# A change to a kernel

A Trainium2 kernel in raw Bass. Each change is traced through the code before it is run; then its result is given, and at the end why.

## The inputs

From the reference program:

~~~python
D_MODEL = 2048
BATCH = 1
SEQ = 256
DEPTH = 1
BRANCH_W = D_MODEL // 2
N_BRANCH = 3
RW_HEAD = 64
RW_HEADS = BRANCH_W // RW_HEAD
RW_DECAY_RANK = 64
RW_AAA_RANK = 64
RW_LN_EPS = 64e-5
RW_COLS = 4 * BRANCH_W + RW_DECAY_RANK + RW_AAA_RANK
SSD_HEAD = 64
SSD_HEADS = BRANCH_W // SSD_HEAD
SSD_GROUPS = 4
SSD_STATE = 128
SSD_CONV = 4
SSD_CHUNK = 128
SSD_XBC = BRANCH_W + 2 * SSD_GROUPS * SSD_STATE
SSD_COLS = BRANCH_W + SSD_XBC + SSD_HEADS
SSD_NORM_EPS = 1e-5
SC_CONV = 3
SC_COLS = 4 * BRANCH_W
GATE_COLS = N_BRANCH * D_MODEL
IN_COLS = RW_COLS + SSD_COLS + SC_COLS + GATE_COLS
NORM_EPS = 1e-6
kernel_name = "hybrid_rwkv7_mamba2_shortconv_gated_merge"
_drawn_inputs = setup_inputs
def setup_inputs(seed: int = 0) -> dict:
    key = jax.random.key(seed)
    ks = jax.random.split(key, 24)
    f32 = jnp.float32
    nrm = lambda k, shape, s: jax.random.normal(k, shape, f32) * s
    dt0 = jnp.exp(jax.random.uniform(ks[14], (DEPTH, SSD_HEADS), f32) * (np.log(0.1) - np.log(0.001)) + np.log(0.001))
    return {
        'x': nrm(ks[0], (BATCH, SEQ, D_MODEL), 1.0),
        'norm_w': 1.0 + nrm(ks[1], (DEPTH, D_MODEL), 0.05),
        'w_in': nrm(ks[2], (DEPTH, D_MODEL, IN_COLS), D_MODEL ** -0.5),
        'rw_mu': jax.random.uniform(ks[3], (DEPTH, RW_COLS), f32),
        'rw_w0': jax.random.uniform(ks[4], (DEPTH, BRANCH_W), f32, -6.0, 1.0),
        'rw_w2': nrm(ks[5], (DEPTH, RW_DECAY_RANK, BRANCH_W), 0.5 * RW_DECAY_RANK ** -0.5),
        'rw_a0': nrm(ks[6], (DEPTH, BRANCH_W), 0.5),
        'rw_a2': nrm(ks[7], (DEPTH, RW_AAA_RANK, BRANCH_W), 0.5 * RW_AAA_RANK ** -0.5),
        'rw_kk': 0.85 + nrm(ks[8], (DEPTH, BRANCH_W), 0.05),
        'rw_ka': 1.0 + nrm(ks[9], (DEPTH, BRANCH_W), 0.05),
        'rw_rk': nrm(ks[10], (DEPTH, RW_HEADS, RW_HEAD), 0.1),
        'rw_ln_w': 1.0 + nrm(ks[11], (DEPTH, BRANCH_W), 0.05),
        'rw_ln_b': nrm(ks[12], (DEPTH, BRANCH_W), 0.01),
        'ssd_conv_w': nrm(ks[13], (DEPTH, SSD_CONV, SSD_XBC), SSD_CONV ** -0.5),
        'ssd_conv_b': nrm(ks[15], (DEPTH, SSD_XBC), 0.01),
        'ssd_dt_bias': dt0 + jnp.log(-jnp.expm1(-dt0)),
        'ssd_a_log': jnp.log(jax.random.uniform(ks[16], (DEPTH, SSD_HEADS), f32, 1.0, 16.0)),
        'ssd_d': 1.0 + nrm(ks[17], (DEPTH, SSD_HEADS), 0.1),
        'ssd_norm_w': 1.0 + nrm(ks[18], (DEPTH, BRANCH_W), 0.05),
        'sc_conv_w': nrm(ks[19], (DEPTH, SC_CONV, BRANCH_W), SC_CONV ** -0.5),
        'w_branch': nrm(ks[20], (DEPTH, N_BRANCH, BRANCH_W, D_MODEL), BRANCH_W ** -0.5),
        'w_out': nrm(ks[21], (DEPTH, D_MODEL, D_MODEL), D_MODEL ** -0.5),
        'final_norm_w': 1.0 + nrm(ks[22], (D_MODEL,), 0.05),
    }
def setup_inputs(seed=0):
    import zlib
    import numpy as np
    out = dict(_drawn_inputs(seed))
    spreads = {}
    factors = {'rw_w2': 8.0,
     'rw_kk': 28.144,
     'rw_ka': 4.437,
     'rw_ln_w': 5.436,
     'rw_ln_b': 41.175,
     'ssd_conv_b': 8.0,
     'ssd_d': 2.846,
     'ssd_norm_w': 3.939}
    for name, (base, spread) in spreads.items():
        noise = np.random.default_rng([zlib.crc32(name.encode()), seed]).standard_normal(out[name].shape)
        drawn = base * np.exp(spread * noise) if base else spread * noise
        out[name] = __import__('jax').numpy.asarray(drawn.astype(out[name].dtype))
    for name, factor in factors.items():
        out[name] = (out[name] * factor).astype(out[name].dtype)
    return out
~~~

## The kernel

This version passes the check below. Parts that the changes do not touch are left out, as marked.

~~~python
from contextlib import ExitStack
import numpy as np
import concourse.bass as bass
from concourse import mybir
F32 = mybir.dt.float32
F32R = mybir.dt.float32r
ALU = mybir.AluOpType
ACT = mybir.ActivationFunctionType
AX = mybir.AxisListType
P = 128
D = 2048
T = 256
W = 1024
KT = D // P
# ... lines 15 to 23 left out
RING = 4
KC = 4
CW = 256
OW = 512
OUT_BANK = (2, 0, 2, 0)
X_BANK = (4, 5, 6, 7, 0, 1)
BLK = 16
CL = 64
NC = T // CL
CPB = P // CL
# ... lines 34 to 38 left out
PRE = PRE_STRIPS * 4
ITER = 20
LAST = 12
MAIN_END = PRE + 7 * ITER + LAST
GATES = 12
GATE_Q = 8
# ... lines 45 to 53 left out
V_P1 = 18
# ... lines 55 to 57 left out
def build_program(nc, x, norm_w, w_in, rw_mu, rw_w0, rw_w2, rw_a0, rw_a2, rw_kk, rw_ka, rw_rk, rw_ln_w, rw_ln_b,
# ... lines 59 to 61 left out
    with ctx:
        def sb(name, shape, dt=F32):
            return ctx.enter_context(nc.sbuf_tensor(name, shape, dt))
        def sem(name):
            return ctx.enter_context(nc.semaphore(name))
        raw = sb("raw", [P, RING, KC, CW])
        whi = sb("whi", [P, RING, KC, CW], F32R)
        wlo = sb("wlo", [P, RING, KC, CW], F32R)
# ... lines 70 to 72 left out
        hlo = sb("hlo", [P, KT, T], F32R)
        ohi = sb("ohi", [P, CT, T], F32R)
        olo = sb("olo", [P, CT, T], F32R)
        o = sb("o", [P, 2, CT, T])
        xtok = o[:, :, :, :].rearrange("p b j t -> p b (j t)")
        work = sb("work", [P, 4096])
# ... lines 79 to 85 stand in the diff
        def lot(a, n=1):
            return lots[:, a, :] if n == 1 else lots[:, a:a + n, :]
        def flat(a, n):
            return lots[:, a:a + n, :].rearrange("p a t -> p (a t)")
# ... lines 90 to 95 left out
        nm = flat(9, 2).rearrange("p (b c e n) -> p b c e n", b=2, e=2, c=CPB)
# ... lines 97 to 106 left out
        xx = flat(26, 2)
        xx4 = xx.rearrange("p (b a n) -> p b a n", b=2, a=4)
        yz = flat(26, 2).rearrange("p (q n) -> p q n", q=4)
        tx = lot(28).rearrange("p (q w n) -> p q w n", q=4, w=2)
        p1 = lot(29)[:, 0:P].rearrange("p (q n) -> p q n", q=4)
# ... lines 112 to 147 left out
        eps3 = sb("eps3", [P, 3])
        lorat = sb("lorat", [P, 2, P])
        lr = sb("lr", [P, T])
        rowst = sb("rowst", [P, 24])
# ... lines 152 to 159 stand in the diff
        xp = sb("xp", [P, 3 + T])
        scm = sb("scm", [P, NG, 384])
        dtc = sb("dtc", [16, 4])
        acs = sb("acs", [16, T])
        acb = sb("acb", [P, 2, T])
        dat = sb("dat", [P, 2, 2, 16])
        acs_d = nc.dram_tensor("acs_rows", (CT, 2 * T), F32, kind="Internal").ap()
        ps = ctx.enter_context(nc.psum_tensor("ps", [P, 8, 512], F32))
# ... lines 168 to 173 stand in the diff
                (A0, rw_a0.rearrange(by_tile, c=P)), (KK, rw_kk.rearrange(by_tile, c=P)),
                (KA, rw_ka.rearrange(by_tile, c=P)), (RK, rw_rk.rearrange("a (r e) c -> (a r) (e c)", e=2)),
                (LNW, rw_ln_w.rearrange(by_tile, c=P)), (LNB, rw_ln_b.rearrange(by_tile, c=P)),
                (NW, norm_w.rearrange(by_tile, c=P)), (SNW, ssd_norm_w.rearrange(by_tile, c=P)),
                (CVW, ssd_conv_w.rearrange("a k (r c) -> (a k r) c", c=P)),
                (CVB, ssd_conv_b.rearrange(by_tile, c=P)),
                (SCW, sc_conv_w.rearrange("a k (r c) -> (a k r) c", c=P))]
        x_in, prm_in, lora_in, dtp_in, dsk_in = (sem(n) for n in ("x_in", "prm_in", "lora_in", "dtp_in", "dsk_in"))
        first_x_in = [sem(f"first_x_in{b}") for b in range(3)]
# ... lines 183 to 194 stand in the diff
        s = {n: sem(n) for n in names.split()}
        block = ctx.enter_context(nc.Block())
        @block.sync
        def _(sp):
# ... lines 199 to 201 left out
            for h in range(2):
                half = slice(h * 1024, h * 1024 + 1024)
                sp.dma_start(xtok[:, 1, half], x[0, P:2 * P, half]).then_inc(first_x_in[1 + h], 16)
            def slot_free(c):
                sp.wait_ge(lo_done, c - (RING - 1))
            def strip(c, cols, widths=(P, P), first=False, quarters=range(4)):
                for q in quarters:
                    if not first:
                        slot_free(c + q)
                    for at, c0, w in ((0, cols[0], widths[0]), (P, cols[1], widths[1])):
                        src = w_in[0, q * KC * P:(q + 1) * KC * P, bass.ds(c0, w)].rearrange("(k p) c -> p k c", p=P)
                        sp.dma_start(raw[:, q, :, at:at + w], src).then_inc(raw_in[q], 16)
            def block_chunk(c, slot, src):
                slot_free(c)
                for k in (1, 0):
                    sp.dma_start(raw_o[:, slot, k, :], src(k)).then_inc(raw_in[slot], 16)
# ... lines 218 to 227 left out
            sp.wait_ge(s["const_z"], 2)
# ... lines 229 to 237 left out
            def main(j, last):
# ... lines 239 to 242 left out
                for q in range(4):
                    if q % 2 == 0:
                        strip(c + 8, cols, quarters=range(q // 2, q // 2 + 1))
                        sp.wait_ge(s["ad_ok"], j * 2 + q // 2 + 1)
                    sp.dma_start(sol_n[8 * q:8 * q + 8, :, :], ad[:, q, :]).then_inc(s["n_in"], 16)
# ... lines 248 to 251 left out
                sp.wait_ge(s["sol_tr"], j + 1)
                for q in range(2):
                    sp.dma_start(tb[:, q, :, :], sol_2[8 * q:8 * q + 8, :, :, :]).then_inc(s["t_in"], 16)
# ... lines 255 to 264 left out
            for n in range(3):
                br = 2 - n
                base = MAIN_END + n * 4 * GATES
                with sp.Fori(0, 4) as i:
                    for y in range(GATES):
                        def src(k):
                            if y < GATE_Q:
                                return w_in[0, (2 * y + k) * P:(2 * y + k + 1) * P, bass.ds(i * OW + (GATE0 + br * D), OW)]
                            kt = 2 * (y - GATE_Q) + k
# ... lines 274 to 299 left out
        def _(pool):
            gp = nc.gpsimd
# ... lines 302 to 306 left out
            gp.memset(eps3[:, 2:3], 1e-5).then_inc(s["const_z"], 1)
            pool.wait_ge(s["const_z"], 1)
# ... lines 309 to 317 left out
            gp.affine_select(out=h1, in_=h1, compare_op=ALU.is_ge, fill=0.0, base=0,
                             pattern=[[-64, 2], [0, 64]], channel_multiplier=1).then_inc(s["const_z"], 1)
            pool.wait_ge(s["const_z"], 2)
            for m, n in ((mask4[:, 0, :], CPB), (mask4[:, 1, :], CPB), (m16s[:], 8), (m16b, 8)):
                v = m.rearrange("p (b u) -> p b u", b=n)
                gp.affine_select(out=v, in_=v, compare_op=ALU.is_ge, fill=0.0, base=0,
                                 pattern=[[-(P // n), n], [0, P // n]], channel_multiplier=1).then_inc(s["const_b"], 1)
            pool.wait_ge(s["const_b"], 4)
# ... lines 326 to 330 left out
            gp.memset(restart[:].rearrange("p (c u) -> p c u", u=CL)[:, :, 0:1], 0.0).then_inc(s["const_m"], 1)
            def kk_square(j):
                pool.wait_ge(s["kk_ok"], j + 1)
                gp.tensor_tensor(ksq, kk, kk, ALU.mult).then_inc(s["kk_sq"], 1)
            def kk_unit(j):
                pool.wait_ge(s["kk_rin"], j + 1)
                gp.tensor_tensor(kh, kk, krin, ALU.mult).then_inc(s["kh_ok"], 1)
                pool.wait_ge(s["cum"], j + 1)
                gp.tensor_tensor(lp, ls, sga[:, 0, :], ALU.subtract).then_inc(s["cum_prev"], 1)
            def main(j, last):
                pool.wait_ge(s["kh_ok"], j + 1)
                gp.tensor_tensor(bv, kh, sga[:, 1, :], ALU.mult).then_inc(s["bv_ok"], 1)
                pool.wait_ge(tile_out, j * ITER_TILES + PRE_TILES + 6)
                gp.tensor_tensor(scx[:, 2:2 + T], scb[:, 1, :], scb[:, 2, :], ALU.mult).then_inc(s["sc_cx"], 1)
                pool.wait_ge(s["yc_ok"], j + 1)
                gp.tensor_tensor(ysq, yc, yc, ALU.mult).then_inc(s["ysq_ok"], 1)
                if not last:
# ... lines 348 to 356 stand in the diff
                main(j, False)
            main(CT - 1, True)
            pool.wait_ge(s["ob_ok"], CT)
            pool.wait_ge(s["oa_ok"], CT)
            for j in range(CT):
                last = gp.tensor_tensor(sqs[:, j, :], o[:, 1, j, :], o[:, 1, j, :], ALU.mult)
            last.then_inc(s["sq_ok"], 1)
        @block.scalar
        def _(act):
# ... lines 366 to 368 left out
            act.wait_ge(s["const_z"], 1)
            sc.activation(rowst[:, 6:7], eps3[:, 0:1], ACT.Sqrt)
            act.wait_ge(first_x_in[0], 16)
            sc.activation(work[:, 0:D], xtok[:, 0, :], ACT.Square, accum_out=rowst[:, 0:1]).then_inc(s["x_sq"], 1)
            act.wait_ge(s["const_z"], 2)
            act.wait_ge(s["x_sq"], 1)
            sc.activation(rowst[:, 2:3], rowst[:, 0:1], ACT.Sqrt, scale=1.0 / D, bias=eps3[:, 0:1]).then_inc(s["x_rt"], 1)
            for h in range(2):
                act.wait_ge(first_x_in[1 + h], 16)
                sc.activation(work[:, D + h * 1024:D + h * 1024 + 1024], xtok[:, 1, h * 1024:h * 1024 + 1024], ACT.Square,
                              accum_out=rowst[:, 1 + 7 * h:2 + 7 * h]).then_inc(s["x_sq"], 1)
                if h == 0:
                    act.wait_ge(s["x_sq"], 2)
                    sc.activation(rowst[:, 9:10], rowst[:, 1:2], ACT.Identity, scale=1.0 / D, bias=eps3[:, 0:1]
                                  ).then_inc(s["x_sq"], 1)
            act.wait_ge(s["x_sq"], 4)
            sc.activation(rowst[:, 3:4], rowst[:, 8:9], ACT.Sqrt, scale=1.0 / D, bias=rowst[:, 9:10]).then_inc(s["x_rt"], 1)
            def split_hi(c, slot, use, width=CW, first=False):
                act.wait_ge(raw_in[slot], use * 32)
                if not first:
                    act.wait_ge(chunk_used, c - (RING - 1))
                sc.activation(whi[:, slot, :, 0:width], raw[:, slot, :, 0:width], ACT.Copy).then_inc(hi_done, 1)
            split_hi(0, 0, 1, P + 16, first=True)
            act.wait_ge(s["prm_t"], 1)
            sc.activation(prm[:, 0:ROWS0], ps[:, 3, 0:ROWS0], ACT.Copy)
            sc.activation(prm[:, P:P + ROWS1], ps[:, 3, P:P + ROWS1], ACT.Copy).then_inc(s["prm_ok"], 1)
            act.wait_ge(s["prm_ok"], 1)
# ... lines 396 to 409 left out
            for k in range(KT):
                act.wait_ge(s["x_tr"], k + 1)
                sc.activation(hhi[:, k, :], ps[:, X_BANK[k % 6], 0:T], ACT.Copy,
                              scale=prm[:, NW + k:NW + k + 1]).then_inc(s["h_hi"], 1)
                if k in (3, 7, 11):
                    split_hi(1 + k // 4, 1 + k // 4, 1, P + 16, first=True)
            act.wait_ge(s["prm_d"], 1)
# ... lines 417 to 424 left out
            for c in range(PRE):
# ... lines 426 to 434 left out
                if c == 26:
                    act.wait_ge(s["dt_tr"], 1)
                    sc.activation(dat[:].rearrange("p w b h -> p (w b h)"), E[:, 0:64], ACT.Copy).then_inc(s["dat_ok"], 1)
                if c == 4:
                    act.wait_ge(s["const_m"], 1)
                    proj(0, 0, 2, pq[:, 0, 1:1 + T])
                    sc.activation(qq[:, 0, :], ps[:, 2, 0:T], ACT.Copy, scale=omm[:, 32:33]).then_inc(tile_out, 1)
# ... lines 442 to 452 left out
                if c == 24:
                    act.wait_ge(s["ranks_sh"], 1)
                    sc.activation(lr[0:64, :], lshift[0:64, :], ACT.Tanh)
                    sc.activation(lr[64:128, :], lshift[64:128, :], ACT.Copy).then_inc(s["lr_ok"], 1)
# ... lines 457 to 465 left out
            def gate_split(n, i, y):
                base = MAIN_END + n * 4 * GATES
# ... lines 468 to 478 left out
            def main(j, last):
                base = PRE + j * ITER
# ... lines 481 to 484 left out
                for t in range(2 * (LAST + GATES) if last else SLOTS):
# ... lines 486 to 500 left out
                    if t == 26:
                        act.wait_ge(s["shifted"], j * 4 + 4)
                        sc.activation(s2g, sh[:, 3, :], ACT.Tanh, scale=0.5).then_inc(s["g_th"], 1)
                    if t == 4:
                        act.wait_ge(s["tr_kb"], j + 1)
                        sc.activation(kdbd.rearrange("p b w n -> p b (w n)"), ps[:, 6:8, 0:T], ACT.Copy
                                      ).then_inc(s["kdbd_ok"], 1)
                    if t == 6:
# ... lines 509 to 512 left out
                        sc.activation(xx4[:, :, 0:4:3, :].rearrange("p b e n -> p e b n"), by_head(ps[:, 6:8, T + P:2 * T]),
                                      ACT.Copy).then_inc(s["vt_ok"], 1)
                    if t == 8:
                        proj(strip0, 0, BANKS[0], xp[:, 3:3 + T]).then_inc(tile_out, 1)
                        proj(strip0, 1, BANKS[0] + 1, zp[:, 0, :])
                        sc.activation(zp[:, 1, :], ps[:, BANKS[0] + 1, 0:T], ACT.Tanh, scale=0.5).then_inc(tile_out, 1)
# ... lines 519 to 528 left out
                    if t == V_XT + 1:
                        act.wait_ge(s["x_tr2"], j + 1)
                        sc.activation(xst.rearrange("p b n -> p (b n)"), E[:, 0:T], ACT.Copy,
                                      scale=0.5).then_inc(s["xst_ok"], 1)
                    if t == 16:
                        proj(strip0 + 1, 0, BANKS[1], scb[:, 0, :]).then_inc(tile_out, 1)
                        proj(strip0 + 1, 1, BANKS[1] + 1, scb[:, 1, :]).then_inc(tile_out, 1)
                    if t == 15:
                        act.wait_ge(s["sol_tr"], j + 1)
                        for q in range(2, 4):
                            act.dma_start(tb[:, q, :, :], sol_2[8 * q:8 * q + 8, :, :, :]).then_inc(s["t_in"], 16)
                    if t == V_P1 + 1:
                        act.wait_ge(s["xv_mm"], j + 1)
# ... lines 542 to 559 stand in the diff
                        act.wait_ge(s["uw_mm"], j + 1)
                        sc.activation(uw.rearrange("p (e b) n -> p e (b n)", e=2), ps[:, 4:6, 0:T], ACT.Copy).then_inc(s["uw_ok"], 1)
                    if t == 23:
                        proj(strip0 + 2, 0, BANKS[2], scb[:, 2, :]).then_inc(tile_out, 1)
                    if t == V_P1 + 5:
                        act.wait_ge(s["yz_mm"], j + 1)
                        sc.activation(yz.rearrange("p q (c n) -> p c q n", c=CPB),
                                      ps[:, 4:6, 0:T].rearrange("p c (q n) -> p c q n", q=4), ACT.Copy).then_inc(s["yz_ok"], 1)
                    if t == 24:
                        proj(strip0 + 2, 1, BANKS[2] + 1, scb[:, 3, :])
                        sc.activation(scc, ps[:, BANKS[2] + 1, 0:T], ACT.Tanh, scale=0.5).then_inc(tile_out, 1)
                        if t // 2 < nchunks:
                            split(t // 2 + AHEAD)
                    if t == 28:
                        act.wait_ge(s["sc_f"], j + 1)
                        sc.activation(ohi[:, bass.ds(j, 1), :], scf.unsqueeze(1), ACT.Copy).then_inc(s["oc_hi"], 1)
# ... lines 576 to 593 left out
            def split_merged(i):
                act.wait_ge(s["mt"], i + 1)
                src = ps[:, 4 + 2 * (i % 2):6 + 2 * (i % 2), :].rearrange("p a (k t) -> p (a k) t", k=2)
                sc.activation(hhi[:, 4 * i:4 * i + 4, :], src, ACT.Copy).then_inc(s["m_hi"], 1)
            for n in range(3):
                if n > 0:
                    base = MAIN_END + n * 4 * GATES
                    act.wait_ge(s["gn_ok"] if n == 1 else s["oa_ok"], CT)
                    act.wait_ge(chunk_used, base)
                    for half in range(2):
                        r = slice(4 * half, 4 * half + 4)
                        sc.activation(ohi[:, r, :], o[:, 2 - n, r, :], ACT.Copy).then_inc(s["osp_hi"], 1)
# ... lines 606 to 638 left out
            def row_root(b):
                act.wait_ge(s["f_sum"], b + 1)
# ... lines 641 to 644 left out
            act.wait_ge(s["z_ok"], 7)
            sc.activation(z[:, 0, 1024:D], z[:, 0, 1024:D], ACT.Copy, scale=rowst[:, 4:5]).then_inc(s["f_hi"], 1)
# ... lines 647 to 649 left out
            act.wait_ge(s["z_ok"], 8)
            for q in (2, 3):
                part = z[:, 1, q * OW:(q + 1) * OW]
                sc.activation(part, part, ACT.Copy, scale=rowst[:, 5:6]).then_inc(s["f_hi"], 1)
            act.wait_ge(s["f_hi"], 3)
            act.dma_start(out[0, P:2 * P, 3 * OW:D], z[:, 1, 3 * OW:D]).then_inc(s["stored"], 16)
        @block.vector
# ... lines 657 to 663 stand in the diff
                dve.wait_ge(s["x_rs"], b + 1)
                ts(rdiag[:, b, :], ident[:], rowst[:, 4 + b:5 + b], None, ALU.mult).then_inc(s["x_n"], 1)
            dve.wait_ge(s["const_z"], 2)
            token_scale(0)
            dve.wait_ge(s["const_m"], 1)
            for e in range(2):
                i = slice(64 - 64 * e, 128 - 64 * e)
# ... lines 671 to 675 left out
            v.tensor_reduce(par[:].rearrange("p h u -> p (h u)"), m16b.rearrange("p (a n) -> p n a", a=4), AX.X, ALU.add
                            ).then_inc(s["const_o"], 1)
            token_scale(1)
            def split_lo(c, slot, width=CW):
# ... lines 680 to 694 left out
            dve.wait_ge(s["prm_ok"], 1)
            for k in range(KT):
                dve.wait_ge(s["h_hi"], k + 1)
                stt(hlo[:, k, :], ps[:, X_BANK[k % 6], 0:T], prm[:, NW + k:NW + k + 1], hhi[:, k, :].bitcast(F32),
                    ALU.mult, ALU.subtract).then_inc(s["h_lo"], 1)
# ... lines 700 to 704 left out
            ts(dskh[:], dsk[:], 0.5, None, ALU.mult).then_inc(s["prm_d"], 1)
            def shift(j, w):
                dve.wait_ge(tile_out, PRE_TILES + j * ITER_TILES - 3 + ORDER[w])
                stt(sh[:, w, :], pq[:, w, 0:T], prm[:, bass.ds(j + (MU + w * CT), 1)], qq[:, w, :], ALU.mult, ALU.add
                    ).then_inc(s["shifted"], 1)
            def shift_k(j):
                shift(j, 1)
                dve.wait_ge(s["shifted"], j * 4 + 1)
# ... lines 713 to 724 left out
            for c in range(PRE):
# ... lines 726 to 735 left out
                if c == 4:
                    dve.wait_ge(tile_out, 1)
                    stt(lshift, pq[:, 0, 0:T], prm[:, MU + 32:MU + 33], qq[:, 0, :], ALU.mult, ALU.add
                        ).then_inc(s["ranks_sh"], 1)
# ... lines 740 to 772 left out
            def gate_split(n, i, y):
                base = MAIN_END + n * 4 * GATES
# ... lines 775 to 790 left out
            def main(j, last):
                base = PRE + j * ITER
# ... lines 793 to 796 left out
                def scores(b):
                    def high(e):
                        q = 2 * b + e
                        tt(s4[:, q, :], ps[:, 4 + e, :], mask4[:].rearrange("p a t -> p (a t)"), ALU.mult
                           ).then_inc(s["score_ok"], 1)
                    dve.wait_ge(s["score_mm"], j * 4 + 2 * b + 2)
                    tt(adt[:], ps[:, 4:6, 256:384], m16s[:].unsqueeze(1).broadcast_to([P, 2, P]), ALU.mult
                       ).then_inc(s["adt_ok"], 1)
# ... lines 805 to 807 left out
                    dve.wait_ge(s["adt_ok"], j * 2 + b + 1)
                    v.tensor_reduce(ad[:, 2 * b:2 * b + 2, :], adt[:].rearrange("p e (b u) -> p e u b", u=BLK), AX.X, ALU.add
                                    ).then_inc(s["ad_ok"], 1)
                    dve.wait_ge(s["ad_ok"], j * 2 + b + 1)
# ... lines 812 to 814 left out
                def solve_step(k):
# ... lines 816 to 819 left out
                    if k > 1:
                        dve.wait_ge(s["sol_r"], j * 9 + k - 1)
                    tt(prod, n.unsqueeze(2).broadcast_to([32, 2, k, k]), x, ALU.mult).then_inc(s["sol_p"], 1)
                    dve.wait_ge(s["sol_p"], j * 9 + k)
                    v.tensor_reduce(sol_t8[:, :, 33 * r + 1:33 * r + 1 + k], prod, AX.X, ALU.add).then_inc(s["sol_r"], 1)
                def solve_corner(k):
                    a, b = slice(0, 8), slice(8, 16)
                    prod = sol_m[:, 0:512].rearrange("p (r t i) -> p r t i", r=8, i=8)
                    left, right, dst = ((sol_n[:, a, b], sol_t[:, b, b], sol_w[:]) if k == 8 else
                                        (sol_t[:, a, a], sol_w[:], sol_t[:, a, b]))
                    dve.wait_ge(s["sol_r"], j * 9 + k - 1)
                    tt(prod, left.unsqueeze(2).broadcast_to([32, 8, 8, 8]),
                       right.rearrange("p i t -> p t i").unsqueeze(1).broadcast_to([32, 8, 8, 8]), ALU.mult
                       ).then_inc(s["sol_p"], 1)
                    dve.wait_ge(s["sol_p"], j * 9 + k)
                    v.tensor_reduce(dst, prod, AX.X, ALU.add).then_inc(s["sol_r"], 1)
# ... lines 836 to 840 left out
                for t in range(2 * (LAST + GATES) if last else SLOTS):
# ... lines 842 to 869 left out
                    if t == 17:
                        dve.wait_ge(s["t_in"], j * 64 + 64)
                        tt(tx.rearrange("p q w (h u) -> p (q w) h u", h=2),
                           tb[:].rearrange("p q w u -> p (q w) u").unsqueeze(2).broadcast_to([P, 8, 2, BLK]),
                           par[:].unsqueeze(1).broadcast_to([P, 8, 2, BLK]), ALU.mult).then_inc(s["tx_ok"], 1)
# ... lines 875 to 877 left out
                    if t == V_P1 + 1:
                        dve.wait_ge(s["p1_mm"], j + 1)
                        tt(p1, B[:, 0:P].rearrange("p (q n) -> p q n", q=4), id32[:].unsqueeze(1).broadcast_to([P, 4, 32]),
                           ALU.add).then_inc(s["p1_ok"], 1)
                        dve.wait_ge(s["rk_mm"], j + 1)
                        tt(bon, E[:, T:2 * T], sh[:, 2, :], ALU.mult).then_inc(s["bon_ok"], 1)
# ... lines 884 to 894 stand in the diff
                            if b == 1:
                                dve.wait_ge(s["yz_ok"], j + 1)
                            tt(nm[:, b].rearrange("p c e n -> p c (e n)"), ps[:, 4:6, T:T + P] if b else ps[:, 6:8, 0:P],
                               ident[:].unsqueeze(1).broadcast_to([P, CPB, P]), ALU.add).then_inc(s["nm_ok"], 1)
                            if b == 0:
                                for e in range(2):
                                    h = slice(64 * e, 64 * e + 64)
                                    op = ts(st[h, 1, e, :], C[h, T:T + 64], gg[h, 0, CL - 1:CL], None, ALU.mult)
                                op.then_inc(s["state_ok"], 1)
                        for e in range(2):
                            h = slice(64 * e, 64 * e + 64)
                            op = tt(yz[h, e:4:2, :], yz[h, e:4:2, :], kr[h, :, 1, :], ALU.add)
                        op.then_inc(s["z_in"], 1)
                    if t == 27:
                        dve.wait_ge(s["shifted"], j * 4 + 4)
# ... lines 910 to 923 left out
                    if t == 9:
                        dve.wait_ge(s["n_in"], j * 64 + 64)
# ... lines 926 to 931 left out
                    if t == 12:
                        solve_corner(9)
                        dve.wait_ge(s["sol_r"], j * 9 + 9)
                        v.tensor_copy(sol_l, sol_t.rearrange("p s t -> p t s")).then_inc(s["sol_tr"], 1)
# ... lines 936 to 1000 left out
            def split_merged(i):
# ... lines 1002 to 1004 left out
                tt(hlo[:, r, :], src, hhi[:, r, :].bitcast(F32), ALU.subtract).then_inc(s["m_lo"], 1)
# ... lines 1006 to 1036 left out
            def outs(i, tail):
# ... lines 1038 to 1048 left out
                def weighted(b):
                    dve.wait_ge(s["out_ok"], i * 2 + (b + 1))
                    tt(z[:, b, cols], xtok[:, b, cols], fnw[:, cols], ALU.mult).then_inc(s["z_ok"], 1)
                def row_scale(b):
                    dve.wait_ge(s["f_sq"], 7 + b)
                    v.tensor_reduce(rowst[:, b:b + 1], rowst[:, 8 + 4 * b:12 + 4 * b], AX.X, ALU.add).then_inc(s["f_sum"], 1)
# ... lines 1055 to 1069 left out
                dve.wait_ge(s["z_ok"], 7)
# ... lines 1071 to 1075 left out
                dve.wait_ge(s["z_ok"], 8)
                scaled(1, 0)
                scaled(1, 1)
            for i in range(4):
                outs(i, i == 3)
# ... lines 1081 to 1089 stand in the diff
                          start=True, stop=True)
            pe.wait_ge(s["x_n"], 1)
            for k in range(6):
                x_tile(k, 0)
            pe.wait_ge(prm_in, 13 * 16)
            tr(ps[:, 3, 0:ROWS0], prow[0:ROWS0, 0, :], ident[0:ROWS0, 0:ROWS0])
            tr(ps[:, 3, P:P + ROWS1], prow[0:ROWS1, 1, :], ident[0:ROWS1, 0:ROWS1]).then_inc(s["prm_t"], 1)
            pe.wait_ge(s["x_n"], 2)
# ... lines 1098 to 1117 stand in the diff
                    op.then_inc(chunk_used, 1)
            def norm_and_logits(j):
                pe.wait_ge(s["kk_sq"], j + 1)
                mm(B[:, 0:T], head1[:], ksq, start=True, stop=True).then_inc(s["kk_mm"], 1)
                pe.wait_ge(lora_in, j * 32 + 32)
                mm(A[:, 0:T], lorat[0:64, 0, :], lr[0:64, :], start=True, stop=True)
                mm(C[:, 0:T], lorat[64:128, 1, :], lr[64:128, :], start=True, stop=True).then_inc(s["lora_mm"], 1)
            for c in range(PRE):
                strip, q = c // 4, c % 4
                if strip == 0:
                    pe.wait_ge(lo_done, c + 1)
                    for k in range(KC):
                        kt = c * KC + k
                        pe.wait_ge(s["h_lo"], kt + 1)
                        for t, width in ((0, P), (1, 16)):
                            op = triple(ps[0:width, 2 + t, 0:T], slice(t * P, t * P + width), c, k, hhi[:, kt, :], hlo[:, kt, :],
                                        kt == 0, kt == KT - 1)
# ... lines 1135 to 1138 left out
                        if kt + 6 < KT:
                            x_tile(kt + 6, 0)
                            x_tile(kt + 6, 1).then_inc(s["x_tr"], 1)
# ... lines 1142 to 1146 left out
                if c == 22:
                    for g in range(NG):
# ... lines 1149 to 1151 left out
                        mm(ps[:, 4 + g, T:384], bg[:, P:T], cg[:, P:T], start=True, stop=True).then_inc(s["sc_mm"], 1)
                if c == 25:
# ... lines 1154 to 1159 left out
                    pe.wait_ge(s["lr_ok"], 1)
                    pe.wait_ge(s["const_o"], 1)
                    norm_and_logits(0)
            def gate_half(n, i, y, b, first=False):
                c = i * GATES + (MAIN_END + n * 4 * GATES + y)
                slot = (MAIN_END + n * 4 * GATES + y) % RING
# ... lines 1166 to 1182 left out
                dst, r = ps[:, (2 if gate else 0) + b, :], slice(b * P, b * P + P)
                for k in range(2):
                    kt = 2 * q + k
# ... lines 1186 to 1201 left out
            def main(j, last):
                base = PRE + j * ITER
                nt = PRE_TILES + j * ITER_TILES
                free = (nt - 3, nt - 1, nt + 1, nt + 5, nt + 3)
                def score(b):
                    for m, src in ((0, kd), (1, bd)):
                        for e in range(2):
                            r = slice(64 * e, 64 * e + 64)
                            for c in range(CPB):
                                u = slice(CL * c, CL * c + CL)
                                dst = ps[u, 4 + e, :].rearrange("p (m w t) -> p m w t", m=2, w=2)[:, m, :, u]
# ... lines 1213 to 1221 stand in the diff
                            mm(ps[side(f), 4 + c, q * 64:q * 64 + 64], uw[side(c), 2 * (q % 2) + q // 2, side(f)],
                               s4[side(c), q, 3 * P + 64 * c:3 * P + 64 * c + 64], start=q == 0, stop=False, skip_group_check=True)
                def transition(b, bank, col):
                    for e in range(2):
                        for c in range(CPB):
                            for f in range(2):
                                mm(ps[side(f), bank + c, col + e * 64:col + e * 64 + 64], uw[side(c), 2 * e + b, side(f)],
                                   kdbd[side(c), b, 1, side(e)], start=b == 0 and e == 0, stop=False, skip_group_check=True)
                    for e in range(2):
                        for c in range(CPB):
                            op = mm(ps[side(1 - e), bank + c, col + e * 64:col + e * 64 + 64], vt[side(c), b, e, :],
                                    kdbd[side(c), b, 0, side(e)], start=False, stop=True, skip_group_check=True)
                    return op
                for t in range(2 * (LAST + GATES) if last else SLOTS):
                    if last and t // 2 >= LAST:
                        gate_half(0, 0, t // 2 - LAST, t % 2, first=True)
                    else:
# ... lines 1239 to 1258 stand in the diff
                    if t == 3:
                        pe.wait_ge(s["prod_ok"], j + 1)
                        for b in range(2):
                            tr(ps[:, 6 + b, 0:P], kd[:, b * P:(b + 1) * P], ident[:])
# ... lines 1263 to 1265 left out
                    if t == 5:
                        for b in range(2):
                            for w, right in enumerate((centre, ident)):
                                for c in range(CPB):
                                    for e in range(2):
                                        r = side(e)
                                        left = kr[r, b, 0, side(c)] if w else sh[r, 2, b * P + CL * c:b * P + CL * c + CL]
                                        op = mm(ps[side(c ^ e if w else c), 6 + e, T + P * w + 64 * b:T + P * w + 64 * b + 64],
                                                left, right[r, r], start=True, stop=True)
                        op.then_inc(s["tr_vk"], 1)
                        score(1)
                    if t == V_P1:
                        pe.wait_ge(s["rk_ok"], j + 1)
                        pe.wait_ge(s["kdbd_ok"], j + 1)
                        pe.wait_ge(s["vt_ok"], j + 1)
                        pe.wait_ge(s["score_ok"], j * 4 + 4)
                        pe.wait_ge(s["tx_ok"], j + 1)
                        mm(E[:, T:2 * T], head1[:], bon, start=True, stop=True).then_inc(s["rk_mm"], 1)
                        for b in range(2):
                            for c in range(CPB):
                                for e in range(2):
                                    r = side(c)
                                    op = mm(ps[side(c ^ e), 6 + e, b * 64:b * 64 + 64], s4[r, 2 * b + e, r],
                                            vt[r, b, e, :], start=True, stop=True)
                        op.then_inc(s["xv_mm"], 1)
                        for q in range(4):
                            for i in range(4):
                                r = slice(32 * i, 32 * i + 32)
                                op = mm(B[r, 32 * q:32 * q + 32], s4[r, q, 2 * P + 32 * i:2 * P + 32 * i + 32], tx[r, q, 1, :],
                                        start=True, stop=True)
                        op.then_inc(s["p1_mm"], 1)
                    if t == V_P1 + 1:
# ... lines 1298 to 1325 stand in the diff
                        transition(0, 6, 0)
                        for w in (1, 0):
                            for e in range(2):
                                op = mm(ps[side(e), 6, T:T + 64], kdbd[side(0), 0, w, side(e)],
                                        uw[side(0), 2 * e, side(1 - e)] if w else vt[side(0), 0, e, :],
                                        start=False, stop=w == 0, skip_group_check=True)
                        op.then_inc(s["nm_mm"], 1)
                        transition(1, 4, T).then_inc(s["nm_mm"], 1)
                        for q in range(1, 4):
                            outputs(q)
                        for q in range(4):
                            for c in range(CPB):
                                op = mm(ps[side(1 - q % 2), 4 + c, q * 64:q * 64 + 64], vt[side(c), q // 2, q % 2, :],
                                        s4[side(c), q, P + 64 * c:P + 64 * c + 64], start=False, stop=True, skip_group_check=True)
                        op.then_inc(s["yz_mm"], 1)
                    if V_ST <= t < V_ST + NC - 1:
# ... lines 1342 to 1344 left out
                        if c == 1:
                            pe.wait_ge(s["yz_ok"], j + 1)
                            pe.wait_ge(s["nm_ok"], j * 2 + 2)
                        else:
                            pe.wait_ge(s["z_in"], j + 1)
# ... lines 1350 to 1364 left out
                    if t == V_VAR:
                        pe.wait_ge(s["ysq_ok"], j + 1)
                        mm(C[:, 0:T], head1[:], ysq, start=True, stop=True).then_inc(s["var_mm"], 1)
                        pe.wait_ge(s["xst_ok"], j + 1)
                        pe.wait_ge(s["seg_g"], j + 1)
                        for e in range(2):
                            h = slice(64 * e, 64 * e + 64)
                            mm(E[h, T:2 * T], xst[:, 0, h], seg[:, e, 0:T], start=True, stop=False, skip_group_check=True)
                            op = mm(E[h, T + P:2 * T], xst[:, 1, h], seg[:, e, T:384], start=False, stop=True,
                                    skip_group_check=True)
# ... lines 1375 to 1398 left out
            def outs(i):
# ... lines 1400 to 1402 left out
                for y, b in order:
# ... lines 1404 to 1414 left out
                    for k in range(2):
                        kt = 2 * y + k
                        r = slice(b * P, b * P + P)
                        dst = ps[:, OUT_BANK[i] + b, :]
# ... lines 1419 to 1445 left out
~~~

## The check

Each version is built for the chip and then run in the instruction-level simulator with its race detector on. The run must end, and the outputs must be finite and agree with the reference within bounds. A version can fail by a data race, a semaphore race, a deadlock, NaN or inf, wrong values, a read of memory that it has not written, or a refusal by the build. The simulator fills memory that was never written with NaN and refuses most reads of bytes that still belong to an earlier tile.

## Change 1, to the kernel above

~~~diff
--- before.py
+++ after.py
@@ -79,7 +79,6 @@
         merged = work[:, :].rearrange("p (b d) -> p b d", b=2)
         kdbd = work[:, 0:512].rearrange("p (b w n) -> p b w n", b=2, w=2)
         uw = work[:, 1024:1536].rearrange("p (q n) -> p q n", q=4)
-        yy = work[:, 1536:2048]
         s4 = work[:, 2048:4096].rearrange("p (q n) -> p q n", q=4)
         bc = work[:, 0:2048].rearrange("p (j t) -> p j t", j=8)
         lots = sb("lots", [P, 44, T])
@@ -152,8 +151,9 @@
         pq = sb("pq", [P, 4, 1 + T])
         adt = sb("adt", [P, 2, P])
         ad = sb("ad", [P, 4, BLK])
-        t32 = sb("t32", [P, 4, P])
-        uu = sb("uu", [P, 512])
+        t64 = sb("t64", [P, 4, 64])
+        zeros = sb("zeros", [P, 512])
+        t1, g1 = (zeros[:, n * P:(n + 1) * P].rearrange("p (q n) -> p q n", q=4) for n in range(2))
         tb = sb("tb", [P, 4, 2, BLK])
         st = sb("st", [P, NC, 2, 64])
         scx = sb("scx", [P, 2 + T])
@@ -168,6 +168,11 @@
         A, B, C, E = (ps[:, n, :] for n in range(4, 8))
         def side(n):
             return slice(64 * n, 64 * n + 64)
+        def quad(n):
+            return slice(32 * n, 32 * n + 32)
+        def block_at(copy, i, *function):
+            return copy(t64[quad(i), :, 32 * (i % 2):32 * (i % 2) + 32].rearrange("p (e b) n -> p e b n", e=2),
+                        ps[quad(i), 4:6, 0:64].rearrange("p e (b n) -> p e b n", b=2), *function)
         BANKS = (0, 2, 0, 0, 2)
         by_tile = "a (r c) -> (a r) c"
         rows = [(MU, rw_mu.rearrange(by_tile, c=P)), (W0, rw_w0.rearrange(by_tile, c=P)),
@@ -183,12 +188,12 @@
         raw_in = [sem(f"raw_in{n}") for n in range(RING)]
         hi_done, lo_done, chunk_used = sem("hi_done"), sem("lo_done"), sem("chunk_used")
         tile_done, tile_out, y_done = sem("tile_done"), sem("tile_out"), sem("y_done")
-        names = """uu_z f_sum z_ok pad_z const_z const_b const_m const_o prm_t prm_ok prm_d x_sq x_rt x_rs x_n x_tr h_hi h_lo ranks_sh lr_ok
+        names = """zeros_z f_sum z_ok pad_z const_z const_b const_m const_o prm_t prm_ok prm_d x_sq x_rt x_rs x_n x_tr h_hi h_lo ranks_sh lr_ok
             bc_s bc_th bc_ok sc_mm scm_ok dt_v dt_e dt_l dt_ae acs_ok
             dt_tr dat_ok shifted lora_mm tanh_wa sig_wa cum cum_prev exps kk_ok kk_sq kk_mm kk_max kk_rt kk_rin
             kh_ok ka_t k2_ok rk_ok rk_mm bon_ok bv_ok prod_ok tr_vk tr_kb vt_ok kdbd_ok score_mm score_ok adt_ok
-            ad_ok n_in sol_p sol_r sol_tr t_in tx_ok p1_mm p1_ok d_mm t32_ok
-            xv_mm xv_ok u_mm u_ok yx_mm yx_ok uw_mm uw_ok yz_mm yz_ok z_in nm_mm
+            ad_ok n_in sol_p sol_r sol_tr t_in tx_ok p1_mm p1_ok d_mm t1_ok t64_ok
+            xv_mm xv_ok g_mm g_ok h_mm h_ok uw_mm uw_ok yz_mm yz_ok z_in nm_mm
             nm_ok state_mm state_ok y_mm yc_ok ysq_ok var_mm var_rt ln_v g_th oa_ok sc_cx sc_s sc_b sc_f oc_hi oc_ok x_s x_th xs_ok z2_ok x_tr2 xst_ok
             acs_st acb_in seg_ok seg_e seg_g yb_mm ob_d ob_ok sq_ok gn_mm gn_rt gn_r gn_ok osp_hi osp_lo gy_ok
             mg_ok mt m_hi m_lo out_mm out_ok f_sq f_act f_rs f_ok f_hi stored"""
@@ -348,9 +353,7 @@
                     kk_square(j + 1)
                     kk_unit(j + 1)
             pool.wait_ge(s["sc_mm"], NG)
-            for t in (t32[:], yy):
-                last = gp.memset(t, 0.0)
-            last.then_inc(s["pad_z"], 1)
+            gp.memset(t64[:], 0.0).then_inc(s["pad_z"], 1)
             kk_square(0)
             kk_unit(0)
             with gp.Fori(0, CT - 1) as j:
@@ -542,18 +545,21 @@
                         act.wait_ge(s["bon_ok"], j + 1)
                         sc.activation(xx4[:, :, 1:3, :].rearrange("p b e n -> p e b n"),
                                       ps[:, 6:8, 0:P].rearrange("p e (b n) -> p e b n", b=2), ACT.Copy).then_inc(s["xv_ok"], 1)
+                        act.wait_ge(s["d_mm"], j + 1)
+                        sc.activation(t1.rearrange("p q n -> p (q n)"), A[:, 64:64 + P], ACT.Copy).then_inc(s["t1_ok"], 1)
+                        act.wait_ge(s["pad_z"], 1)
+                        for i in (0, 2):
+                            op = block_at(sc.activation, i, ACT.Copy)
+                        op.then_inc(s["t64_ok"], 1)
                     if t == V_P1 + 3:
-                        act.wait_ge(s["u_mm"], j + 1)
-                        for c in range(CPB):
-                            r = slice(64 * c, 64 * c + 32)
-                            op = sc.activation(uu[r, :].rearrange("p (e n) -> p e n", e=2), ps[r, 4:6, 0:T], ACT.Copy)
-                        op.then_inc(s["u_ok"], 1)
+                        act.wait_ge(s["g_mm"], j + 1)
+                        sc.activation(g1.rearrange("p (e b) n -> p e (b n)", e=2), ps[:, 4:6, 0:64], ACT.Copy).then_inc(s["g_ok"], 1)
                     if t == V_P1 + 4:
-                        act.wait_ge(s["yx_mm"], j + 1)
-                        for c in range(CPB):
-                            w = slice(64 * c + 32, 64 * c + 64)
-                            op = sc.activation(yy[w, :].rearrange("p (e n) -> p e n", e=2), ps[w, 6:8, 0:T], ACT.Copy)
-                        op.then_inc(s["yx_ok"], 1)
+                        act.wait_ge(s["h_mm"], j + 1)
+                        for i in (0, 2):
+                            r = slice(32 * i, 32 * i + 32)
+                            op = sc.activation(t64[r, :, 32:64], A[r, 0:P].rearrange("p (q n) -> p q n", q=4), ACT.Copy)
+                        op.then_inc(s["h_ok"], 1)
                         act.wait_ge(s["x_s"], j * 4 + 4)
                         sc.activation(cvt, cv, ACT.Tanh, scale=0.5).then_inc(s["x_th"], 1)
                     if t == V_P1 + 4:
@@ -657,7 +663,7 @@
         def _(dve):
             v = nc.vector
             tt, ts, stt = v.tensor_tensor, v.tensor_scalar, v.scalar_tensor_tensor
-            v.memset(uu[:], 0.0).then_inc(s["uu_z"], 1)
+            v.memset(zeros[:], 0.0).then_inc(s["zeros_z"], 1)
             def token_scale(b):
                 dve.wait_ge(s["x_rt"], b + 1)
                 v.reciprocal(rowst[:, 4 + b:5 + b], rowst[:, 2 + b:3 + b]).then_inc(s["x_rs"], 1)
@@ -884,11 +890,9 @@
                     if t == V_P1 + 1:
                         dve.wait_ge(s["d_mm"], j + 1)
                         dve.wait_ge(s["pad_z"], 1)
-                        for i in range(4):
-                            r = slice(32 * i, 32 * i + 32)
-                            op = v.tensor_copy(t32[r, :, r].rearrange("p (e b) n -> p e b n", e=2),
-                                               ps[r, 4:6, 0:64].rearrange("p e (b n) -> p e b n", b=2))
-                        op.then_inc(s["t32_ok"], 1)
+                        for i in (1, 3):
+                            op = block_at(v.tensor_copy, i)
+                        op.then_inc(s["t64_ok"], 1)
                     if t == V_P1 + 5:
                         for b in range(2):
                             dve.wait_ge(s["nm_mm"], j * 2 + b + 1)
@@ -1081,9 +1085,9 @@
         @block.tensor
         def _(pe):
             mm, tr = nc.tensor.matmul, nc.tensor.transpose
-            pe.wait_ge(s["uu_z"], 1)
+            pe.wait_ge(s["zeros_z"], 1)
             for n in range(4):
-                mm(ps[:, 4 + n % 2, :], uu[:, 0:P], uu[:], start=True, stop=True)
+                mm(ps[:, 4 + n % 2, :], zeros[:, 0:P], zeros[:], start=True, stop=True)
             pe.wait_ge(s["const_z"], 2)
             def x_tile(k, b):
                 return mm(ps[:, X_BANK[k % 6], b * P:(b + 1) * P], xtok[:, b, k * P:(k + 1) * P], rdiag[:, b, :],
@@ -1098,20 +1102,19 @@
             for k in range(6):
                 x_tile(k, 1).then_inc(s["x_tr"], 1)
             pe.wait_ge(s["prm_ok"], 1)
-            def triple(dst, wcol, slot, k, khi, klo, first, last, ready=()):
+            def triple(dst, wcol, slot, k, khi, klo, first, last, ready=lambda: None):
                 a, b = whi[:, slot, k, wcol], wlo[:, slot, k, wcol]
                 mm(dst, a, khi, start=first, stop=False)
                 mm(dst, a, klo, start=False, stop=False)
-                for signal, value in ready:
-                    pe.wait_ge(s[signal], value)
+                ready()
                 return mm(dst, b, khi, start=False, stop=last)
-            def half_chunk(c, slot, q, t, bank, ready=()):
+            def half_chunk(c, slot, q, t, bank, ready=lambda: None):
                 if t == 0:
                     pe.wait_ge(lo_done, c + 1)
                 for k in range(KC):
                     kt = q * KC + k
                     op = triple(ps[:, bank + t, 0:T], slice(t * P, t * P + P), slot, k, hhi[:, kt, :],
-                                hlo[:, kt, :], kt == 0, kt == 4 * KC - 1, ready if k == KC - 1 else ())
+                                hlo[:, kt, :], kt == 0, kt == 4 * KC - 1, ready if k == KC - 1 else lambda: None)
                 if q == 3 and t == 0:
                     op.then_inc(tile_done, 1)
                 if t == 1:
@@ -1213,9 +1216,25 @@
                                 op = mm(dst, src[r, b * P + CL * c:b * P + CL * c + CL], kr[r, b, :, u], start=True, stop=True)
                             if m == 1:
                                 op.then_inc(s["score_mm"], 1)
-                def solved(b, e, h, right, first):
-                    return mm(ps[side(h ^ e), 4 + e, b * P:b * P + P], t32[side(h), 2 * e + b, side(h)], right, start=first,
-                              stop=True, skip_group_check=True)
+                def ready_behind(t):
+                    if t == 5:
+                        pe.wait_ge(s["score_ok"], j * 4 + 2)
+                        pe.wait_ge(s["adt_ok"], j * 2 + 1)
+                        pe.wait_ge(s["shifted"], j * 4 + 3)
+                        pe.wait_ge(s["kdbd_ok"], j + 1)
+                    if t == V_P1 + 1:
+                        pe.wait_ge(s["p1_ok"], j + 1)
+                    if t == V_P1 + 2:
+                        pe.wait_ge(s["t1_ok"], j + 1)
+                        pe.wait_ge(s["t64_ok"], j * 2 + 2)
+                    if t == V_P1 + 3:
+                        pe.wait_ge(s["g_ok"], j + 1)
+                    if t == V_P1 + 4:
+                        pe.wait_ge(s["h_ok"], j + 1)
+                        pe.wait_ge(s["xv_ok"], j + 1)
+                    if t == V_P1 + 5:
+                        pe.wait_ge(s["uw_ok"], j + 1)
+                        pe.wait_ge(s["bon_ok"], j + 1)
                 def outputs(q):
                     for c in range(CPB):
                         for f in range(2):
@@ -1239,20 +1258,7 @@
                         c, a = t // 2, t // 8
                         if t % 8 < 2:
                             pe.wait_ge(tile_out, free[a] + t % 2)
-                        ready = ()
-                        if t == 5:
-                            ready = (("score_ok", j * 4 + 2), ("adt_ok", j * 2 + 1), ("shifted", j * 4 + 3), ("kdbd_ok", j + 1))
-                        elif t == V_P1 + 1:
-                            ready = (("p1_ok", j + 1),)
-                        elif t == V_P1 + 2:
-                            ready = (("t32_ok", j + 1), ("xv_ok", j + 1))
-                        elif t == V_P1 + 3:
-                            ready = (("u_ok", j + 1),)
-                        elif t == V_P1 + 4:
-                            ready = (("yx_ok", j + 1),)
-                        elif t == V_P1 + 5:
-                            ready = (("uw_ok", j + 1), ("bon_ok", j + 1))
-                        half_chunk(base + c, c % RING, c % 4, t % 2, BANKS[a], ready)
+                        half_chunk(base + c, c % RING, c % 4, t % 2, BANKS[a], lambda: ready_behind(t))
                     if t == 33 and not last:
                         pe.wait_ge(s["var_rt"], j + 1)
                         norm_and_logits(j + 1)
@@ -1298,28 +1304,33 @@
                         for q in range(4):
                             b, e = q // 2, q % 2
                             for i in range(4):
-                                r, o = slice(32 * i, 32 * i + 32), slice(32 * (i ^ 2 * e), 32 * (i ^ 2 * e) + 32)
-                                op = mm(ps[o, 4 + e, 32 * b:32 * b + 32], p1[r, q, :], tx[r, q, 0, :], start=True, stop=True)
+                                r, o = quad(i), quad(i ^ 2 * e)
+                                mm(ps[o, 4 + e, 32 * b:32 * b + 32], p1[r, q, :], tx[r, q, 0, :], start=True, stop=True)
+                            for i in (0, 2):
+                                r, x = quad(i), 64 + 32 * (2 * e + b)
+                                op = mm(A[r, x:x + 32], tx[r, q, 0, :], p1[r, q, :], start=True, stop=True)
                         op.then_inc(s["d_mm"], 1)
                     if t == V_P1 + 2:
                         for b in range(2):
+                            for c in range(CPB):
+                                for e in range(2):
+                                    r, o = quad(2 * c), quad(2 * (c ^ e) + 1)
+                                    op = mm(ps[o, 4 + e, 32 * b:32 * b + 32],
+                                            s4[r, 2 * b + e, 2 * P + 64 * c + 32:2 * P + 64 * c + 64], t1[r, 2 * e + b, :],
+                                            start=True, stop=True)
+                        op.then_inc(s["g_mm"], 1)
+                    if t == V_P1 + 3:
+                        for q in range(4):
                             for h in range(2):
-                                for e in range(2):
-                                    op = solved(b, e, h, xx[side(h), (2 * b + e) * P:(2 * b + e) * P + P], b == 0)
-                        op.then_inc(s["u_mm"], 1)
-                    if t == V_P1 + 3:
-                        for b in range(2):
-                            for h in range(2):
-                                for e in range(2):
-                                    op = mm(ps[side(h ^ e), 6 + e, b * P:b * P + P],
-                                            s4[side(h), 2 * b + e, 2 * P + 64 * h:2 * P + 64 * h + 64],
-                                            uu[side(h), (2 * e + b) * P:(2 * e + b) * P + P], start=True, stop=True)
-                        op.then_inc(s["yx_mm"], 1)
+                                r = quad(2 * h + 1)
+                                op = mm(A[quad(2 * h), 32 * q:32 * q + 32], g1[r, q, :], t64[r, q, 32:64], start=True, stop=True)
+                        op.then_inc(s["h_mm"], 1)
                     if t == V_P1 + 4:
                         for b in range(2):
                             for h in range(2):
                                 for e in range(2):
-                                    op = solved(b, e, h, yy[side(h), (2 * e + b) * P:(2 * e + b) * P + P], False)
+                                    op = mm(ps[side(h ^ e), 4 + e, b * P:b * P + P], t64[side(h), 2 * e + b, :],
+                                            xx[side(h), (2 * b + e) * P:(2 * b + e) * P + P], start=True, stop=True)
                         op.then_inc(s["uw_mm"], 1)
                     if t == V_P1 + 5:
                         outputs(0)
~~~

### Trace

1. Hunks in order.
- `yy` goes (work 1536:2048).
- `t32` and `uu` become `t64` [P,4,64] and `zeros` [P,512]; `t1` and `g1` are `zeros` columns 0:128 and 128:256.
- `quad` and `block_at` are added: PSUM banks 4 and 5, columns 0:64, into `t64`.
- Semaphores t32_ok, u_*, yx_* and uu_z become t1_ok, t64_ok, g_*, h_* and zeros_z.
- Pool clears only `t64`.
- ACT gains the `t1` copy and blocks 0,2 at V_P1+1, the `g1` copy at +3 and the H copy at +4.
- DVE keeps blocks 1,3.
- PE: warm-up renamed, `ready` becomes a callable, extra products go to A[:,64:192], then G, H and one full product.

2. Does the algebra hold? Stored `t64` diagonal blocks are p1ᵀ·tx = Tᵀ. The added `mm(A[r, x:x+32], tx[r, q, 0, :], p1[r, q, :])` gives txᵀ·p1 = T, at x = 64+32(2e+b), so `t1` has index 2e+b. G uses lhsT = s4 block (Lᵀ) and rhs = t1, giving L·T0. H is G1ᵀ·T1ᵀ = (T1·L·T0)ᵀ, placed in `t64[quad(0 or 2), :, 32:64]`. The old path computed T x and then added T·L·(T x) with the same sign. The lower left blocks stay zero from Pool's memset. The algebra agrees.

3. Do head swaps agree for e=1? D goes to quad i^2, so `t64` is in the swapped domain. `t1` stays in quad i, as does s4. For c=0,e=1, G reads s4 and t1 in quad 0 and writes quad 3 of bank 5. H reads g1 and t64 in quad 3 and writes quad 2 of A. The final product reads t64 and xx in side 1 and writes side 0 of bank 5, as `solved` did. For c=1,e=0: quad 2 to quad 3 of bank 4, H to quad 2. Consistent.

4. Is anything unwritten read? `t1` copies A[:,64:192] on all partitions, though quads 1,3 receive no D transposes. The four warm-up matmuls filled banks 4 and 5 with zeros, and scores followed, so those bytes exist; G reads only quads 0,2 of `t1`. `g1` likewise copies even quads holding D blocks and H reads only odd quads. `t64` is cleared before use: both `act.wait_ge(s["pad_z"], 1)` and DVE's same wait stand before the writes.

5. Is aliasing `zeros` safe? PE reads `zeros` in warm-up; ACT writes `t1` after `d_mm`, attached to a later matmul. TensorE matmuls complete in program order, so the reads are over. DVE's memset is before `zeros_z`, which PE awaited. Next trip, `t1` is rewritten after d_mm ≥ j+2, behind G of trip j. Closed.

6. Semaphore counts. `t64_ok` gets one increment from ACT and one from DVE per trip. j=0 waits 2, j=3 waits 8, j=7 waits 16. DVE cannot run a trip ahead, since its next increment needs d_mm ≥ j+2, which PE issues after `t64_ok` ≥ 2j+2. Thus the wait needs both. t1, g and h are single-producer, once per trip.

7. Could the callable misfire? `half_chunk` invokes it immediately within the same t, on k=KC-1, between the second and third matmul. V_P1+5=23 is still inside the `half_chunk` range of the last trip (t<24). At t=22 it waits `h_ok` and `xv_ok`; the moved xv wait still precedes the sole read of xx. Whether other left-out users of lots 26,27 mind the longer life of xx is not printed.

8. Deadlock? ACT at V_P1+1 now awaits d_mm. PE needs p1_ok and `lo_done`. DVE increments p1_ok before its own d_mm wait, in the same block. DVE already awaited d_mm there, and ACT later awaited u_mm, now g_mm. At t=21 ACT awaits g_mm (PE t=20); at t=22 it awaits h_mm (PE t=21). No printed cycle; the left-out split positions are not guessed.

9. PSUM writes against readers. D transposes overwrite bank 4 columns 64:192 after score_ok ≥ 4j+4. G writes quads 1,3 after `t1_ok` and both `t64_ok`. H writes A quads 0,2 after `g_ok`. The full product follows `h_ok`. Row tiles: each bank × quadrant receives from one row tile within each of D, G and H. All these products use start=True and stop=True, so no partial sum is lost.

10. Readers against readers after d_mm. ACT:
`act.wait_ge(s["d_mm"], j + 1)`, then `sc.activation(t1..., A[:, 64:64 + P], ACT.Copy)`. This reads bank 4 in all four quadrants. DVE: `dve.wait_ge(s["d_mm"], j + 1)`, pad_z, then `block_at(v.tensor_copy, i)` for i in (1,3): `ps[quad(i), 4:6, 0:64]`, bank 4 in quads 1 and 3. Does any edge order them? ACT's earlier `bon_ok` wait orders only DVE's bon and the DVE work before it, not the `block_at` copies after it. DVE has no wait on t1_ok, and ACT has none on DVE's t64_ok. For j=0, both are released by d_mm=1. The even/odd split of `block_at` keeps those copies apart, but the full-height `t1` copy crosses into DVE's quads. The columns are disjoint (64:192 against 0:64), which does not help: the Trainium skill's PSUM page says two different engines on one bank × 32-partition quadrant collide, reads against reads and disjoint columns included.

11. Does printed code treat such pairs as needing an edge? ACT awaits `bon_ok` before reading banks 6:8 next to DVE's read of E. DVE awaits `yz_ok` before reading `ps[:,4:6,T:T+P]` beside ACT's read of 0:T. Both fit ordering of reader pairs, and the new pair has no such line.

12. Operand legality: fp32 PSUM reads, partition starts 0/32/64/96, K=32 tiles; nothing illegal. SBUF shrinks.

13. Weighing: values, counts and initialisation hold. The one fault is the unordered ACT/DVE pair on bank 4, quads 1 and 3, present from the first trip. The forecast is a PSUM bank conflict, with doubt only over whether the detector reports a pair of reads.

Verdict before the run: it fails with a data race (chance of passing: 35 in 100).

### Result

The version failed with a data race.

~~~text
PsumBankConflict: PSUM bank conflict (core 0): DVE READ(ps) and the earlier Activation READ(ps) both use PSUM bank 4, partitions 32-63, and nothing orders them: the earlier instruction is Activation instruction #129 and engine DVE is only synchronized with Activation instructions through #127.
Prior Instruction I-1597 : ACT Activation wait:S[d_mm]>=R[Activation_tmp_1447] out=[dt.float32@zeros_set:[[512, 128], [1, 128]]] in=[dt.float32@ps_set+2112:[[4096, 128], [1, 128]], 0, 1, 0] func=ActivationFunctionType.Copy  update:S[t1_ok]++1
Current Instruction I-2923 : DVE TensorCopy wait:S[pad_z]>=1 out=[dt.float32@t64_set+8224:[[256, 32], [64, 4], [1, 32]]] in=[dt.float32@ps_set+133120:[[4096, 32], [512, 2], [1, 64]]] 
~~~

## Trying a fix

Step 10 found this fault. Offset 2112 is bank 4, column 64: the full-height `t1` copy. Offset 133120 is partition 32, bank 4, column 0: `block_at` with `i` = 1. `t1` is used only in quads 0 and 2, so its copy can stay there.

~~~diff
--- before.py
+++ after.py
@@ -547,5 +547,7 @@
                                       ps[:, 6:8, 0:P].rearrange("p e (b n) -> p e b n", b=2), ACT.Copy).then_inc(s["xv_ok"], 1)
                         act.wait_ge(s["d_mm"], j + 1)
-                        sc.activation(t1.rearrange("p q n -> p (q n)"), A[:, 64:64 + P], ACT.Copy).then_inc(s["t1_ok"], 1)
+                        for i in (0, 2):
+                            op = sc.activation(t1[quad(i), :, :].rearrange("p q n -> p (q n)"), A[quad(i), 64:64 + P], ACT.Copy)
+                        op.then_inc(s["t1_ok"], 1)
                         act.wait_ge(s["pad_z"], 1)
                         for i in (0, 2):
~~~

ACT now reads banks 4 and 5 only in quads 0 and 2 after `d_mm`, while DVE reads quads 1 and 3. G needs no other `t1` rows, and `t1_ok` still rises once a trip, after the second copy. The full-height `g1` copy follows `t64_ok` through PE, and the H copy keeps to quads 0 and 2. The main risk is a second conflict with a left-out reader that this stop hid. Chance of passing: 84 in 100.

The patched version passed the check.

The run confirms that the narrowed `t1` copy removes the conflict, and no second one showed; the patched version was not run on a chip. It cures the fault without a new wait. One ACT copy becomes two, no part of the change is lost, and no other printed place needs mending. The forecast's "only in quads 0 and 2" fits `V_P1 + 1` alone: `g1` still reads `ps[:, 4:6, 0:64]` full height.

## Why change 1 failed

The deciding rule is in the Trainium skill's PSUM page: two engines on one bank and 32-partition quadrant must be kept apart, reads against reads and disjoint columns included. Before the change, ACT's next read of banks 4 and 5 waited for `u_mm`, which PE reached only after DVE's `t32_ok`. On a chip overlapping reads would be harmed: that page measures `PSUM_COLLISION` and wrong data for ScalarE reads with VectorE reads (this kernel not run there).

The trace in hindsight. Step 10 decided it, and step 11 supported it with two printed reader pairs that are ordered.

Recounted: `t64_ok` waits are 2, 8 and 16 for j = 0, 3 and 7; V_P1+5 is 23, below 24; the extra products cover columns 64 to 192.

The result settles step 13's doubt: the detector does report a pair of reads. The patched version's pass is consistent with steps 2, 3 and 6, whose products, quadrants and increment counts it keeps. It showed no fault from the longer life of lots 26 and 27 in step 7 or the split positions in step 8, which rest on left-out lines.

To carry over. When a PSUM access is added to one engine and no wait orders it against another engine's access, compare bank and 32-partition quadrant of each pair, reads included. Where a pair shares both, order the two accesses, or narrow one to quadrants that the other does not touch if its consumers allow that.
